# Gather packing factor, weight-ring depth, and two-phase storage for expert indices and gates

A Trainium2 kernel in raw Bass, reviewed for correctness before it was run.

## The reference

~~~python
import jax, jax.numpy as jnp
from jax import lax
import numpy as np
D_MODEL = 1024
BATCH = 1
SEQ = 256
DEPTH = 2
N_A_LAYERS = DEPTH // 2
N_B_LAYERS = DEPTH - N_A_LAYERS
EPS = 1e-6
HG_EXPAND = 128
HG_HEADS = D_MODEL // HG_EXPAND
HG_DK = D_MODEL // HG_HEADS
HG_DV = D_MODEL // HG_HEADS
HG_CHUNK = 64
DIL_GROUPS = ((128, 1), (512, 4), (2048, 16))
N_GROUPS = len(DIL_GROUPS)
HEAD_DIM = 128
KV_PER_GROUP = 2
Q_PER_KV = 2
Q_WIDTH = N_GROUPS * KV_PER_GROUP * Q_PER_KV * HEAD_DIM
KV_WIDTH = N_GROUPS * KV_PER_GROUP * HEAD_DIM
ATT_OUT_WIDTH = KV_PER_GROUP * Q_PER_KV * HEAD_DIM
ROT_DIM = HEAD_DIM // 4
ROPE_THETA = 500000.0
Q_BLOCK = 128
PEER_HEADS = 8
PEER_TOPK = 16
N_KEYS = 128
N_EXPERTS = N_KEYS * N_KEYS
PEER_DKEY = 256
PEER_CHUNK = 128
kernel_name = "yoco_hgrn2_dilated_attn_peer"
def rmsnorm(x, g):
    xf = x.astype(jnp.float32)
    y = xf * lax.rsqrt(jnp.mean(xf * xf, axis=-1, keepdims=True) + EPS)
    return (y * g.astype(jnp.float32)).astype(x.dtype)
def rope_partial(x, pos):
    half = ROT_DIM // 2
    inv = ROPE_THETA ** (-jnp.arange(half, dtype=jnp.float32) * 2.0 / ROT_DIM)
    ang = pos.astype(jnp.float32)[:, None] * inv[None, :]
    ang = ang.reshape((1, pos.shape[0]) + (1,) * (x.ndim - 3) + (half,))
    cos, sin = jnp.cos(ang), jnp.sin(ang)
    xr = x[..., :ROT_DIM].astype(jnp.float32)
    x1, x2 = xr[..., :half], xr[..., half:]
    rot = jnp.concatenate([x1 * cos - x2 * sin, x2 * cos + x1 * sin], axis=-1)
    return jnp.concatenate([rot.astype(x.dtype), x[..., ROT_DIM:]], axis=-1)
def hgrn2_mixer(h, norm_g, w_in, lb, out_g, w_out):
    B, S, _ = h.shape
    nc = S // HG_CHUNK
    xn = rmsnorm(h, norm_g)
    q, fr, i, g = jnp.split(xn @ w_in, 4, axis=-1)
    q = jax.nn.silu(q.astype(jnp.float32))
    f = lb + (1.0 - lb) * jax.nn.sigmoid(fr.astype(jnp.float32))
    k = 1.0 - f
    logf = jnp.log(f)
    def to_chunks(t, d):
        return t.astype(jnp.float32).reshape(B, nc, HG_CHUNK, HG_HEADS, d).transpose(1, 0, 3, 2, 4)
    qc, kc, gc = to_chunks(q, HG_DK), to_chunks(k, HG_DK), to_chunks(logf, HG_DK)
    vc = to_chunks(i, HG_DV)
    causal = jnp.tril(jnp.ones((HG_CHUNK, HG_CHUNK), dtype=bool))
    def step(state, inp):
        qt, kt, vt, gt = inp
        b = jnp.cumsum(gt, axis=-2)
        inter = jnp.einsum('bhcd,bhde->bhce', qt * jnp.exp(b), state)
        diff = b[:, :, :, None, :] - b[:, :, None, :, :]
        decay = jnp.exp(jnp.where(causal[None, None, :, :, None], diff, -jnp.inf))
        scores = jnp.einsum('bhid,bhijd,bhjd->bhij', qt, decay, kt)
        intra = jnp.einsum('bhij,bhje->bhie', scores, vt)
        b_last = b[:, :, -1:, :]
        new_state = jnp.exp(b_last[:, :, 0, :])[..., None] * state + jnp.einsum(
            'bhjd,bhje->bhde', kt * jnp.exp(b_last - b), vt)
        return new_state, inter + intra
    s0 = jnp.zeros((B, HG_HEADS, HG_DK, HG_DV), jnp.float32)
    _, o = lax.scan(step, s0, (qc, kc, vc, gc))
    o = o.transpose(1, 0, 3, 2, 4).reshape(B, S, HG_HEADS, HG_DV)
    o = rmsnorm(o, out_g) * jax.nn.silu(g.astype(jnp.float32).reshape(B, S, HG_HEADS, HG_DV))
    return o.reshape(B, S, D_MODEL).astype(h.dtype) @ w_out
def shared_kv(h, kv_norm, w_kv, k_norm):
    B, S, _ = h.shape
    pos = jnp.arange(S)
    k, v = jnp.split(rmsnorm(h, kv_norm) @ w_kv, 2, axis=-1)
    k = k.reshape(B, S, N_GROUPS, KV_PER_GROUP, HEAD_DIM)
    v = v.reshape(B, S, N_GROUPS, KV_PER_GROUP, HEAD_DIM)
    k = rope_partial(rmsnorm(k, k_norm), pos)
    return k, v
def dilated_attention(h, k, v, norm_g, w_q, q_norm, w_o):
    B, S, _ = h.shape
    pos = jnp.arange(S)
    q = (rmsnorm(h, norm_g) @ w_q).reshape(B, S, N_GROUPS, KV_PER_GROUP, Q_PER_KV, HEAD_DIM)
    q = rope_partial(rmsnorm(q, q_norm), pos)
    scale = HEAD_DIM ** -0.5
    def block(s0):
        t = s0 + jnp.arange(Q_BLOCK)
        qb = lax.dynamic_slice_in_dim(q, s0, Q_BLOCK, axis=1)
        outs, lses = [], []
        for gi, (w, d) in enumerate(DIL_GROUPS):
            m = jnp.arange(w // d + 1)
            idx = t[:, None] - d * m[None, :]
            valid = idx >= 0
            idxc = jnp.maximum(idx, 0)
            kg = jnp.take(k[:, :, gi], idxc, axis=1)
            vg = jnp.take(v[:, :, gi], idxc, axis=1)
            s = jnp.einsum('bqkrd,bqmkd->bqkrm', qb[:, :, gi], kg).astype(jnp.float32) * scale
            s = jnp.where(valid[None, :, None, None, :], s, -jnp.inf)
            lse = jax.nn.logsumexp(s, axis=-1)
            p = jnp.exp(s - lse[..., None])
            o = jnp.einsum('bqkrm,bqmkd->bqkrd', p.astype(vg.dtype), vg)
            outs.append(o.astype(jnp.float32))
            lses.append(lse)
        alpha = jax.nn.softmax(jnp.stack(lses, axis=0), axis=0)
        comb = jnp.sum(alpha[..., None] * jnp.stack(outs, axis=0), axis=0)
        return comb.astype(h.dtype)
    starts = jnp.arange(S // Q_BLOCK) * Q_BLOCK
    o = lax.map(block, starts)
    o = jnp.moveaxis(o, 0, 1).reshape(B, S, ATT_OUT_WIDTH)
    return o @ w_o
def peer(h, norm_g, w_q, sub_keys, u, v):
    B, S, D = h.shape
    T = B * S
    half = PEER_DKEY // 2
    xn = rmsnorm(h, norm_g).reshape(T, D)
    q = (xn @ w_q).reshape(T, PEER_HEADS, PEER_DKEY)
    s1 = jnp.einsum('thd,nd->thn', q[..., :half], sub_keys[0]).astype(jnp.float32)
    s2 = jnp.einsum('thd,nd->thn', q[..., half:], sub_keys[1]).astype(jnp.float32)
    v1, i1 = lax.top_k(s1, PEER_TOPK)
    v2, i2 = lax.top_k(s2, PEER_TOPK)
    cand = (v1[..., :, None] + v2[..., None, :]).reshape(T, PEER_HEADS, PEER_TOPK * PEER_TOPK)
    cs, ci = lax.top_k(cand, PEER_TOPK)
    e1 = jnp.take_along_axis(i1, ci // PEER_TOPK, axis=-1)
    e2 = jnp.take_along_axis(i2, ci % PEER_TOPK, axis=-1)
    experts = (e1 * N_KEYS + e2).reshape(T, PEER_HEADS * PEER_TOPK)
    gates = jax.nn.softmax(cs, axis=-1).reshape(T, PEER_HEADS * PEER_TOPK)
    def chunk(args):
        xc, ec, gc = args
        uc = jnp.take(u, ec, axis=0)
        z = jnp.einsum('td,ted->te', xc, uc).astype(jnp.float32)
        act = jax.nn.gelu(z) * gc
        vc = jnp.take(v, ec, axis=0)
        return jnp.einsum('te,ted->td', act.astype(vc.dtype), vc)
    nch = T // PEER_CHUNK
    out = lax.map(chunk, (xn.reshape(nch, PEER_CHUNK, D),
                          experts.reshape(nch, PEER_CHUNK, -1),
                          gates.reshape(nch, PEER_CHUNK, -1)))
    return out.reshape(B, S, D).astype(h.dtype)
def setup_inputs(seed: int = 0) -> dict:
    key = jax.random.key(seed)
    ks = jax.random.split(key, 20)
    nrm = jax.random.normal
    D = D_MODEL
    return {
        "x": nrm(ks[0], (BATCH, SEQ, D), jnp.float32),
        "hgrn_norm": 1.0 + 0.02 * nrm(ks[1], (N_A_LAYERS, D), jnp.float32),
        "hgrn_w_in": nrm(ks[2], (N_A_LAYERS, D, 4 * D), jnp.float32) * D ** -0.5,
        "hgrn_lb_logits": 0.1 * nrm(ks[3], (N_A_LAYERS + 1, D), jnp.float32),
        "hgrn_out_norm": 1.0 + 0.02 * nrm(ks[4], (N_A_LAYERS, HG_DV), jnp.float32),
        "hgrn_w_out": nrm(ks[5], (N_A_LAYERS, D, D), jnp.float32) * D ** -0.5,
        "kv_norm": 1.0 + 0.02 * nrm(ks[6], (D,), jnp.float32),
        "w_kv": nrm(ks[7], (D, 2 * KV_WIDTH), jnp.float32) * D ** -0.5,
        "k_norm": 1.0 + 0.02 * nrm(ks[8], (HEAD_DIM,), jnp.float32),
        "attn_norm": 1.0 + 0.02 * nrm(ks[9], (N_B_LAYERS, D), jnp.float32),
        "w_q": nrm(ks[10], (N_B_LAYERS, D, Q_WIDTH), jnp.float32) * D ** -0.5,
        "q_norm": 1.0 + 0.02 * nrm(ks[11], (N_B_LAYERS, HEAD_DIM), jnp.float32),
        "w_o": nrm(ks[12], (N_B_LAYERS, ATT_OUT_WIDTH, D), jnp.float32) * ATT_OUT_WIDTH ** -0.5,
        "ffn_norm": 1.0 + 0.02 * nrm(ks[13], (DEPTH, D), jnp.float32),
        "peer_w_q": nrm(ks[14], (DEPTH, D, PEER_HEADS * PEER_DKEY), jnp.float32) * D ** -0.5,
        "peer_sub_keys": nrm(ks[15], (DEPTH, 2, N_KEYS, PEER_DKEY // 2), jnp.float32) * (PEER_DKEY // 2) ** -0.5,
        "peer_u": nrm(ks[16], (DEPTH, N_EXPERTS, D), jnp.float32) * D ** -0.5,
        "peer_v": nrm(ks[17], (DEPTH, N_EXPERTS, D), jnp.float32) * PEER_HEADS ** -0.5,
    }
def reference(x, hgrn_norm, hgrn_w_in, hgrn_lb_logits, hgrn_out_norm, hgrn_w_out,
              kv_norm, w_kv, k_norm, attn_norm, w_q, q_norm, w_o,
              ffn_norm, peer_w_q, peer_sub_keys, peer_u, peer_v):
    lbs = jnp.cumsum(jax.nn.softmax(hgrn_lb_logits.astype(jnp.float32), axis=0), axis=0)
    h = x
    k_sh, v_sh = None, None
    for layer in range(DEPTH):
        if layer < N_A_LAYERS:
            h = h + hgrn2_mixer(h, hgrn_norm[layer], hgrn_w_in[layer], lbs[layer],
                                hgrn_out_norm[layer], hgrn_w_out[layer]).astype(h.dtype)
        else:
            if layer == N_A_LAYERS:
                k_sh, v_sh = shared_kv(h, kv_norm, w_kv, k_norm)
            j = layer - N_A_LAYERS
            h = h + dilated_attention(h, k_sh, v_sh, attn_norm[j], w_q[j],
                                      q_norm[j], w_o[j]).astype(h.dtype)
        h = h + peer(h, ffn_norm[layer], peer_w_q[layer], peer_sub_keys[layer],
                     peer_u[layer], peer_v[layer]).astype(h.dtype)
    return h
_drawn_inputs = setup_inputs
def setup_inputs(seed=0):
    import zlib
    import numpy as np
    out = dict(_drawn_inputs(seed))
    spreads = {}
    factors = {'kv_norm': 5.058, 'k_norm': 6.104, 'attn_norm': 7.297, 'q_norm': 6.089}
    for name, (base, spread) in spreads.items():
        noise = np.random.default_rng([zlib.crc32(name.encode()), seed]).standard_normal(out[name].shape)
        drawn = base * np.exp(spread * noise) if base else spread * noise
        out[name] = __import__('jax').numpy.asarray(drawn.astype(out[name].dtype))
    for name, factor in factors.items():
        out[name] = (out[name] * factor).astype(out[name].dtype)
    return out
~~~

## The kernel before

This version passed the check below.

Parts that the change does not touch are left out, as marked.

~~~python
import concourse.bass as bass
from concourse import mybir
from contextlib import ExitStack
F32 = mybir.dt.float32
U32 = mybir.dt.uint32
U8 = mybir.dt.uint8
ALU = mybir.AluOpType
ACT = mybir.ActivationFunctionType
AX = mybir.AxisListType
P = 128
D = 1024
KT_D = D // P
TILES = 2
EPS = 1e-6
HG_HEADS = D // P
LEVELS = 7
HALF = P // 2
HD = 128
N_GROUPS, KV_PER_GROUP, Q_PER_KV = 3, 2, 2
NQH = N_GROUPS * KV_PER_GROUP * Q_PER_KV
NKH = N_GROUPS * KV_PER_GROUP
NJH = KV_PER_GROUP * Q_PER_KV
HALF_ROT = HD // 8
HEADS = 8
TOPK = 16
PART = 2
PARTS = ((0, 1), (1, 1), (2, 2), (4, 2), (6, 2))
N_KEYS = 128
N_EXPERTS = N_KEYS * N_KEYS
PHASES = 4
RING = 8
GROUPS = TOPK // RING
ROUNDS = HEADS * GROUPS
SLOTS = HEADS * TOPK
WRING = 3
CHUNK = 2048
PACK = 4
TOK = P // PACK
GELU_CUBE = 0.044715
GELU_SCALE = 0.7978845608028654
LOWEST = -3.0e38
EARLY, LATER, LATE = 3, 7, 3
ROW_LINKS = 4
PIECES = (((0, 512, 2, 0), (512, 256, 1, 512), (768, 256, 1, 0)), ((0, 512, 1, 0), (512, 512, 1, 512)))
RSQRT_SEED = float(0x5F3759DF)
W_IN, W_OUT, W_KV, W_Q, W_O, W_P0, W_P1, W_END = 0, 16, 20, 26, 32, 34, 42, 50
LAYER_ROWS = ((*range(W_IN, W_KV), *range(W_P0, W_P1)), (*range(W_KV, W_P0), *range(W_P1, W_END)))
LENT, AHEAD = 7, 3
LENT_FIRST = W_KV
LENT_OF = (RING // 2, LENT - RING // 2)
def place_chunks():
    rows, homes, ringed, kept = [], [], [], []
    for layer, t in ((0, 0), (0, 1), (1, 0), (1, 1)):
        for m, row in enumerate(LAYER_ROWS[layer]):
            n = len(rows)
            if m == len(LAYER_ROWS[layer]) - 1:
                homes.append(("kept", layer))
                kept.append(n)
            elif (layer, t) == (0, 0) and m >= LENT_FIRST:
                homes.append(("lent", m - LENT_FIRST))
            elif (layer, t) == (0, 1) and m < AHEAD:
                homes.append(("ahead", m))
            else:
                homes.append(("ring", len(ringed)))
                ringed.append(n)
            rows.append(row)
    return rows, homes, ringed, kept
CHUNKS, HOMES, RINGED, KEPT = place_chunks()
GAIN_ROWS = 5
ROW_HG, ROW_KV, ROW_ATT, ROW_F0, ROW_F1 = range(GAIN_ROWS)
GAIN_HG = GAIN_KV = 0
GAIN_F0 = GAIN_F1 = 1
GAIN_ATT = 2
PLANS = {
    0: ["R", "Rm", "R", "Rm", "R", "Rm"] + ["m"] * 9 + [""],
    1: ["R", "Rm", "R", "Rm", "Rm", "Rm"] + ["m"] * 9 + [""],
    2: ["R", "Rm", "R", "Rm", "Rm", "Rm"] + ["m"] * 9 + [""],
    3: ["R", "R", "R", "R", "R", "R"],
}
class Chain:
    def __init__(self, engine, sem):
        self.engine, self.sem, self.n, self.base, self.step = engine, sem, 0, 0, None
    def tick(self, ins):
        self.n += 1
        ins.then_inc(self.sem, 1)
# ... lines 86 to 91 left out
        assert self.n == self.per, self.n
        self.base, self.n, self.step = self.base + count * self.per, 0, None
def later_half(a, level):
    return a.rearrange("p (b s w) -> p b s w", s=2, w=P >> level)[:, :, 1, :]
class Count:
    def __init__(self):
        self.chunks = 0
        self.banks = 0
        self.parts = 0
        self.alone = -1
        self.transposes = 0
        self.normed = 0
        self.pairs = 0
        self.met = {}
    def next(self, name, n=1):
        self.met[name] = self.met.get(name, 0) + n
        return self.met[name]
def build(nc, x_d, wall_d, gains_d, lb_d, headg_d, rope_d, amask_d, lmask_d, ident_d, iota_d, skt_d,
          u_d, v_d, out_d):
    ctx = ExitStack()
    with ctx:
        def sb(name, shape, dt=F32):
            return ctx.enter_context(nc.sbuf_tensor(name, shape, dt))
        def sem(name):
            return ctx.enter_context(nc.semaphore(name))
        u_ring = sb("u_ring", [P, RING, D])
        v_ring = sb("v_ring", [P, RING, D])
        lent = [ring[:, 2 * n:2 * n + 2, :].rearrange("p r d -> p (r d)") for ring in (u_ring, v_ring)
                for n in range(RING // 2)][0:LENT]
        kept = sb("kept", [P, CHUNK])
        w_ring = sb("w_ring", [P, WRING, CHUNK])
        h = sb("h", [P, TILES, D])
        xp = sb("xp", [P, D])
        xrep = sb("xrep", [P, PACK, D])
        xn = sb("xn", [P, D])
        xT = sb("xT", [P, KT_D, P])
        gains = sb("gains", [P, 3, D])
        headg = sb("headg", [P, 3, HD])
        lbl = sb("lbl", [P, 2, HG_HEADS])
        lb_a = sb("lb_a", [P, HG_HEADS])
        lb_b = sb("lb_b", [P, HG_HEADS])
        rope = sb("rope", [P, TILES, 2, HALF_ROT])
        lmask = sb("lmask", [P, LEVELS + 1, P], U8)
        ident = sb("ident", [P, P])[:, :]
        stack = sb("stack", [P, TOK])[:, :]
        iota = sb("iota", [P, TOPK])
        ones = sb("ones", [P, P])
        skt = sb("skt", [P, 2, 2, N_KEYS])
        idx_all = sb("idx_all", [P, PHASES * SLOTS], U32)
        gate_all = sb("gate_all", [P, PHASES * SLOTS])
        arena = sb("arena", [P, 12 * D])
        def part(first, size):
            return arena[:, first:first + size]
        qT, kT, bT, eT, qe, ke, gi, raw, on, sT, vi, state = (part(n * D, D) for n in range(12))
        keyT = part(0, NKH * TILES * P).rearrange("p (n t) -> p n t", n=NKH)
        val = part(1536, TILES * NKH * HD).rearrange("p (t n) -> p t n", t=TILES)
        amask = part(6912, 1152)
        rp = part(3072, 4 * NQH * HALF_ROT).rearrange("p (m n r) -> p m n r", m=4, n=NQH)
        ks = part(4608, NKH * HD)
        qs = part(5376, NQH * HD)
        sq = part(10240, 1536)
        qhT = part(10240, NQH * P).rearrange("p (n t) -> p n t", n=NQH)
        pr = part(8192, 768)
        prT = part(8960, 768).rearrange("p (n t) -> p n t", n=6)
        oat = part(9728, 512)
        qpT = [part(first, 2048).rearrange("p (n t) -> p n t", n=2 * HEADS) for first in (4096, 4608)]
        ahead = [part(first, CHUNK) for first in (6144, 0, 2048)]
        s_all = part(8192, 2048).rearrange("p (n a k) -> p n a k", n=HEADS, a=2)
        ms = sb("ms", [P, 16])
        rs = sb("rs", [P, 16])
        rt = sb("rt", [P, 16])
        hr = sb("hr", [P, 1])
        xr = sb("xr", [P, TILES])
        den = sb("den", [P, 4])
        nmx = sb("nmx", [P, 4])
        tv = sb("tv", [P, PART, 2, TOPK])
        ti = sb("ti", [P, PART, 2, TOPK], U32)
        tif = sb("tif", [P, PART, 2, TOPK])
        cand = sb("cand", [P, PART, TOPK * TOPK])
        cs = sb("cs", [P, PART, TOPK])
        ci = sb("ci", [P, PART, TOPK], U32)
        ab = sb("ab", [P, PART, 2, TOPK], U32)
        abf = sb("abf", [P, PART, 2, TOPK])
        hot = xn[:, :].rearrange("p (m n) -> p m n", n=TOPK)
        ef = sb("ef", [P, PART, 2, TOPK])
        flat = sb("flat", [P, 2, PART * TOPK])
        gsum = sb("gsum", [P, PART])
        z = sb("z", [P, TOPK])
        zi = sb("zi", [P, TOPK])
        ez = sb("ez", [P, TOPK])
        gz = sb("gz", [P, TOPK])
        act_w = sb("act_w", [P, TOPK])
        diag = sb("diag", [P, RING, TOK])
        def pb(name, width):
            return ctx.enter_context(nc.psum_tensor(name, [P, width], F32))
        acc = pb("acc", D)
        bank = [pb("bank0", 512), pb("bank1", 512)]
        tr = pb("tr", D)
# ... lines 190 to 194 left out
        gain_in = sem("gain_in")
        w_in = [sem(f"w_in{r}") for r in range(WRING)]
        lent_in = [sem("lent_in_u"), sem("lent_in_v")]
        lent_free = sem("lent_free")
# ... lines 199 to 241 left out
        PHASE_OF = [(0, 0), (0, 1), (1, 0), (1, 1)]
# ... lines 243 to 245 left out
        def run(rows_of, mixer, route):
# ... lines 247 to 250 left out
            for parts[0] in side(0):
                pass
            for phase in range(PHASES):
                following = side(phase + 1) if phase + 1 < PHASES else iter(())
                plan = PLANS[phase]
                for done, kinds in enumerate(plan):
                    rows_of(phase, done, done + 1)
                    for kind in kinds:
                        if kind == "R":
                            next(parts[phase])
                        else:
                            parts[phase + 1] = next(following)
                if len(plan) < ROUNDS:
                    rows_of(phase, len(plan), ROUNDS - GROUPS)
                    rows_of(phase, ROUNDS - GROUPS, ROUNDS)
                assert next(following, None) is None and next(parts[phase], None) is None
        @block.sync
        def _(sp):
# ... lines 269 to 271 left out
            for dst, src in (gain(GAIN_HG, ROW_HG), (ident, ident_d), (lbl[:, :, :], lb_d)):
                sp.dma_start(dst, src).then_inc(consts_in, 16)
            sp.sem_inc(w_used, WRING)
            def load(n):
                src = wall_d[CHUNKS[n]]
                kind, at = HOMES[n]
                if kind == "ring":
                    if at >= WRING:
                        sp.wait_ge(w_used, WRING + RINGED[at - WRING] + 1)
                    sp.dma_start(w_ring[:, at % WRING, :], src).then_inc(w_in[at % WRING], 16)
                elif kind == "lent":
                    sp.dma_start(lent[at], src).then_inc(lent_in[2 * at // RING], 16)
                elif kind == "ahead":
                    sp.dma_start(ahead[at], src).then_inc(ahead_in, 16)
                elif n in KEPT[0::2]:
                    if n > KEPT[0]:
                        sp.wait_ge(w_used, WRING + KEPT[1] + 1)
                    sp.dma_start(kept[:, :], src).then_inc(kept_in, 16)
            def stream(first, count):
                for n in range(first, first + count):
                    load(n)
            stream(0, WRING)
            for dst, src in ((on, lmask_d), (headg[:, :, :], headg_d), gain(GAIN_F0, ROW_F0), (skt[:, :, :, :], skt_d),
                             (iota[:, :], iota_d), (h[:, 1, :], x_d[1]), gain(GAIN_ATT, ROW_ATT)):
                sp.dma_start(dst, src).then_inc(later_in, 16)
            stream(WRING, W_OUT - WRING)
            stream(LENT_FIRST, RING // 2)
            stream(W_OUT, W_KV - W_OUT)
            stream(LENT_FIRST + RING // 2, RING // 2)
            at = LENT_FIRST + RING
            sp.wait_ge(arena_free, 1)
            stream(at, len(LAYER_ROWS[0]))
            at += len(LAYER_ROWS[0])
            sp.wait_ge(mixed, TILES)
            for dst, src in ((amask, amask_d), gain(GAIN_KV, ROW_KV), (rope[:, :, :, :], rope_d)):
                sp.dma_start(dst, src).then_inc(late_in, 16)
            for t in range(TILES):
                stream(at, W_P0 - W_KV)
                at += W_P0 - W_KV
                if t == 0:
                    sp.wait_ge(acc_read, 1)
                    dst, src = gain(GAIN_F1, ROW_F1)
                    sp.dma_start(dst, src).then_inc(gain_in, 16)
                stream(at, W_END - W_P1)
                at += W_END - W_P1
            assert at == len(CHUNKS)
            sp.wait_ge(acc_read, PHASES - 1)
            sp.dma_start(out_d[0], h[:, 0, :]).then_inc(stored, 16)
            for c in range(2):
                s = slice(c * 512, (c + 1) * 512)
                sp.wait_ge(acc_read, PHASES + c)
                sp.dma_start(out_d[1, :, s], h[:, 1, s]).then_inc(stored, 16)
            sp.wait_ge(stored, 16 * 3)
        @block.gpsimd
        def _(pool):
            nc.gpsimd.memset(qe, 0.0).then_inc(cleared, 1)
            nc.gpsimd.memset(sT, 0.0).then_inc(cleared, 1)
            pool.sem_inc(u_used, RING)
            pool.sem_inc(v_used, 1 + RING)
            def fetch(ring, table, arrived, n, r):
                slot = n * RING + r
                chunk = r // 2 + (RING // 2 if ring is v_ring else 0)
                if n == 0 and chunk < LENT:
                    pool.wait_ge(lent_free, chunk + 1)
                if ring is u_ring:
                    pool.wait_ge(u_used, slot + 1)
                else:
                    pool.wait_ge(v_used, slot + 2)
                nc.gpsimd.indirect_dma_start(
                    out=ring[:, r, :], out_offset=None, in_=table,
                    in_offset=bass.IndirectOffsetOnAxis(ap=idx_all[:, slot:slot + 1], axis=0)).then_inc(arrived[r], 16)
            for n in range(PHASES * ROUNDS):
                if n % GROUPS == 0:
                    pool.wait_ge(idx_ready, n // GROUPS + 1)
                for r in range(RING):
                    fetch(u_ring, u_d, u_in, n, r)
                for r in range(RING):
                    fetch(v_ring, v_d, v_in, n, r)
        @block.vector
        def _(dve):
            V = nc.vector
            chain = Chain(dve, dve_side)
            rows = Chain(dve, dve_rows)
            link, tick = chain.link, chain.tick
            count = Count()
            def tt(out, a, b, op):
                return V.tensor_tensor(out, a, b, op)
            def wait_next(sem, n=1):
                dve.wait_ge(sem, count.next(sem.name, n))
            def over(ap, n):
                return ap.unsqueeze(2).to_broadcast([P, ap.shape[1], n])
            def rsqrt(n, count_of):
                y, m, t = rs[:, 0:n], ms[:, 0:n], rt[:, 0:n]
                link(V.tensor_scalar(m, m, 1.0 / count_of, EPS, ALU.mult, ALU.add))
                link(V.tensor_scalar(t.bitcast(U32), m.bitcast(U32), 1, None, ALU.logical_shift_right))
                tick(V.tensor_scalar(y.bitcast(U32), t.bitcast(U32), -1.0, RSQRT_SEED, ALU.mult, ALU.add))
                link(V.tensor_scalar(m, m, -0.5, None, ALU.mult))
                for _ in range(3):
                    if n == 1:
                        link(V.scalar_tensor_tensor(out=t, in0=y, scalar=m, in1=y, op0=ALU.mult, op1=ALU.mult))
                    else:
                        link(tt(t, y, y, ALU.mult))
                        link(tt(t, t, m, ALU.mult))
                    link(V.scalar_tensor_tensor(out=y, in0=t, scalar=1.5, in1=y, op0=ALU.add, op1=ALU.mult))
            def token_rsqrt(t):
                link(V.scalar_tensor_tensor(out=xn[:, :], in0=h[:, t, :], scalar=1.0, in1=h[:, t, :],
                                            op0=ALU.mult, op1=ALU.mult, accum_out=ms[:, 0:1]))
                rsqrt(1, D)
            def head_rsqrt(src, n):
                link(V.tensor_reduce(ms[:, 0:n], src.rearrange("p (n e) -> p n e", n=n), AX.X, ALU.add))
                rsqrt(n, HD)
            def scale_gain(t, gain, dst, scale):
                link(V.scalar_tensor_tensor(out=dst, in0=h[:, t, :], scalar=scale, in1=gains[:, gain, :],
                                            op0=ALU.mult, op1=ALU.mult))
                count.transposes += 1
                count.normed = count.transposes
                dve.sem_inc(to_transpose, 1)
            def ask():
                dve.sem_inc(argument, 1)
# ... lines 391 to 410 left out
            def hgrn(t):
# ... lines 412 to 415 left out
                if t == 0:
                    lower_bound()
                    link(V.tensor_reduce(stack, ident.rearrange("p (c m) -> p m c", c=PACK), AX.X, ALU.add))
                    dve.sem_inc(stack_ready, 1)
                count.banks += 1
# ... lines 421 to 598 left out
            def key_part(p):
                lo, heads = PARTS[p]
                if p < 3:
                    wait_next(projected)
                pairs = [(n, a) for n in range(heads) for a in range(2)]
                sc = lambda m: s_all[:, lo + m[0], m[1], :]
                first = lambda a, m: a[:, m[0], m[1], 0:8]
                last = lambda a, m: a[:, m[0], m[1], 8:16]
                each([lambda m: V.max(first(tv, m), sc(m))], pairs)
                each([lambda m: V.max_index(first(ti, m), first(tv, m), sc(m)),
                      lambda m: V.match_replace(sc(m), first(tv, m), sc(m), LOWEST)], pairs)
                each([lambda m: V.max(last(tv, m), sc(m))], pairs)
                each([lambda m: V.max_index(last(ti, m), last(tv, m), sc(m))], pairs)
                for n in range(heads):
                    tick(tt(cand[:, n, :].rearrange("p (a b) -> p a b", a=TOPK), over(tv[:, n, 0, :], TOPK),
                            tv[:, n, 1:2, :].to_broadcast([P, TOPK, TOPK]), ALU.add))
                link(V.tensor_copy(tif[:, 0:heads, :, :], ti[:, 0:heads, :, :]))
            def pair_part(phase, p):
                layer, t = PHASE_OF[phase]
                lo, heads = PARTS[p]
                dve.wait_ge(transposed, count.normed)
                hot_n = hot[:, 0:2 * heads * TOPK, :]
                each([lambda n: V.max(cs[:, n, 0:8], cand[:, n, :])], range(heads))
                each([lambda n: V.max_index(ci[:, n, 0:8], cs[:, n, 0:8], cand[:, n, :]),
                      lambda n: V.match_replace(cand[:, n, :], cs[:, n, 0:8], cand[:, n, :], LOWEST)], range(heads))
                each([lambda n: V.max(cs[:, n, 8:16], cand[:, n, :])], range(heads))
                m = heads * TOPK
                g3 = flat[:, 1, 0:m].rearrange("p (n k) -> p n k", n=heads)
                tick(tt(g3, cs[:, 0:heads, :], cs[:, 0:heads, 0:1].to_broadcast([P, heads, TOPK]), ALU.subtract))
                each([lambda n: V.max_index(ci[:, n, 8:16], cs[:, n, 8:16], cand[:, n, :])], range(heads))
                ask()
                tick(V.tensor_scalar(ab[:, 0:heads, 0, :], ci[:, 0:heads, :], 4, None, ALU.logical_shift_right))
                link(V.tensor_scalar(ab[:, 0:heads, 1, :], ci[:, 0:heads, :], TOPK - 1, None, ALU.bitwise_and))
                link(V.tensor_copy(abf[:, 0:heads, :, :], ab[:, 0:heads, :, :]))
                link(tt(hot_n, over(abf[:, 0:heads, :, :].rearrange("p n a k -> p (n a k)"), TOPK),
                        iota[:, :].unsqueeze(1).to_broadcast([P, 2 * heads * TOPK, TOPK]), ALU.is_equal))
                h4 = hot_n.rearrange("p (m k) n -> p m k n", k=TOPK)
                link(tt(h4, h4, tif[:, 0:heads, :, :].rearrange("p n a k -> p (n a) k").unsqueeze(2)
                        .to_broadcast([P, 2 * heads, TOPK, TOPK]), ALU.mult))
                link(V.tensor_reduce(ef[:, 0:heads, :, :].rearrange("p n a k -> p (n a k)"), hot_n, AX.X, ALU.add))
                link(V.scalar_tensor_tensor(out=flat[:, 0, 0:m].rearrange("p (n k) -> p n k", n=heads), in0=ef[:, 0:heads, 0, :],
                                            scalar=float(N_KEYS), in1=ef[:, 0:heads, 1, :],
                                            op0=ALU.mult, op1=ALU.add))
                tick(V.tensor_scalar(flat[:, 0, 0:m], flat[:, 0, 0:m], float(layer * N_EXPERTS), None, ALU.add))
                answer()
                link(V.tensor_reduce(gsum[:, 0:heads], g3, AX.X, ALU.add))
                link(V.reciprocal(gsum[:, 0:heads], gsum[:, 0:heads]))
                link(V.scalar_tensor_tensor(out=g3, in0=g3, scalar=0.5, in1=over(gsum[:, 0:heads], TOPK), op0=ALU.mult,
                                            op1=ALU.mult))
                dve.sem_inc(slots_ready, 1)
                count.parts += 1
                turned = bank[count.banks % 2]
                count.banks += 1
                dve.wait_ge(slots_turned, count.parts)
                first = phase * SLOTS + lo * TOPK
                V.tensor_copy(idx_all[:, first:first + m], turned[:, 0:m]).then_inc(idx_ready, heads)
                link(V.tensor_copy(gate_all[:, first:first + m], turned[:, m:2 * m]))
                dve.sem_inc(bank_read, 1)
            def route(phase):
                layer, t = PHASE_OF[phase]
                if phase == TILES:
                    dve.wait_ge(gain_in, 16)
                for first, width, of, _ in PIECES[layer]:
                    s = slice(first, first + width)
                    count.chunks += of
                    dve.wait_ge(w_used, WRING + count.chunks)
                    hc = h[:, t, s]
                    link(tt(hc, hc, bank[count.banks % 2][:, 0:width], ALU.add))
                    dve.sem_inc(bank_read, 1)
                    count.banks += 1
                    link(tt(xp[:, s], hc, gains[:, (GAIN_F0, GAIN_F1)[layer], s], ALU.mult))
                    count.transposes += 1
                    dve.sem_inc(to_transpose, 1)
                count.normed = count.transposes
                dve.sem_inc(mixed, 1)
                token_rsqrt(t)
                link(V.tensor_copy(xr[:, t:t + 1], rs[:, 0:1]))
                dve.sem_inc(factor_ready, 1)
                yield
                dve.wait_ge(transposed, count.normed)
                link(V.tensor_scalar(xp[:, :], xp[:, :], xr[:, t:t + 1], None, ALU.mult))
                dve.sem_inc(xn_ready, 1)
                count.chunks += 8
                count.banks += 5
                key_part(0)
                pair_part(phase, 0)
                count.banks += 3
                yield
                key_part(1)
                pair_part(phase, 1)
                count.banks += 2
                yield rest(phase)
            def rest(phase):
                for p in range(2, len(PARTS)):
                    key_part(p)
                    yield
                    pair_part(phase, p)
                    yield
            def mixer(phase):
                layer, t = PHASE_OF[phase]
                return (attention if layer else hgrn)(t)
            def gather(phase, lo, hi):
                layer, t = PHASE_OF[phase]
                first = phase * ROUNDS + lo
                def round_of(i, n):
                    at = lambda per, value: value if i is None else i * (GROUPS * per) + value
                    g = (lo + n) % GROUPS
                    c = slice(g * RING, (g + 1) * RING)
                    for r in range(RING):
                        if lo + n == 0 and r < PACK:
                            dve.wait_ge(rep_read, PACK * phase + r + 1)
                        dve.wait_ge(u_in[r], at(16, 16 * (first + n + 1)))
                        V.scalar_tensor_tensor(out=u_ring[:, r, :], in0=u_ring[:, r, :], scalar=1.0, in1=xrep[:, r % PACK, :],
                                               op0=ALU.mult, op1=ALU.mult,
                                               accum_out=z[:, g * RING + r:g * RING + r + 1]).then_inc(u_used, 1)
                    dve.wait_ge(u_used, at(RING, RING + (first + n + 1) * RING))
                    gate = (first + n) * RING
                    gate = gate_all[:, gate:gate + RING] if i is None else gate_all[:, bass.ds(i * (GROUPS * RING) + gate, RING)]
                    rows.tick(tt(gz[:, c], gate, z[:, c], ALU.mult))
                    rows.link(tt(zi[:, c], z[:, c], z[:, c], ALU.mult))
                    rows.link(V.tensor_scalar(zi[:, c], zi[:, c], GELU_CUBE, 1.0, ALU.mult, ALU.add))
                    rows.link(tt(zi[:, c], zi[:, c], z[:, c], ALU.mult))
                    dve.sem_inc(zi_ready, 1)
                    dve.wait_ge(ez_ready, at(1, first + n + 1))
                    V.scalar_tensor_tensor(out=act_w[:, c], in0=ez[:, c], scalar=1.0, in1=gz[:, c], op0=ALU.add,
                                           op1=ALU.mult).then_inc(act_ready, 1)
                if hi - lo > GROUPS:
                    with dve.Fori(0, (hi - lo) // GROUPS) as i:
                        rows.enter(i, ROW_LINKS * GROUPS)
                        for n in range(GROUPS):
                            round_of(i, n)
                    rows.leave((hi - lo) // GROUPS)
                else:
                    for n in range(hi - lo):
                        round_of(None, n)
                if hi == ROUNDS and phase + 1 == PHASES:
                    dve.wait_ge(acc_done, phase + 1)
                    for c in range(2):
                        s = slice(c * 512, (c + 1) * 512)
                        link(V.tensor_copy(h[:, t, s], acc[:, s]))
                        dve.sem_inc(acc_read, 1)
            level_buffers = ((qe, ke), (xn[:, :], raw))
            link(V.memset(ones[:, :], 1.0))
            dve.wait_ge(x_in, 16)
            run(gather, mixer, route)
        @block.scalar
        def _(act):
            A = nc.scalar
            chain = Chain(act, act_side)
            link, tick = chain.link, chain.tick
            count = Count()
            def wait_next(sem, n=1):
                act.wait_ge(sem, count.next(sem.name, n))
            def give(out, in_, func, **more):
                wait_next(argument)
                link(A.activation(out, in_, func, **more))
                act.sem_inc(value, 1)
            def take_transposes(*copies):
                count.transposes += 1
                act.wait_ge(transposed, count.transposes)
                for n, (dst, src) in enumerate(copies):
                    (link if n == len(copies) - 1 else tick)(A.activation(dst, src, ACT.Copy))
                act.sem_inc(transposes_read, 1)
            def take_width(dst):
                take_transposes(*((dst[:, 4 * c:4 * c + 4, :].rearrange("p n t -> p (n t)"), tr[:, c * 512:(c + 1) * 512])
                                  for c in range(2)))
            def take_bank(chunks, *moves):
                count.chunks += chunks
                act.wait_ge(w_used, WRING + count.chunks)
                source = bank[count.banks % 2]
                for n, (dst, first, width, func, scale) in enumerate(moves):
# ... lines 770 to 911 left out
            def mixer(phase):
                layer, t = PHASE_OF[phase]
                return (attention if layer else hgrn)(t)
            def gather(phase, lo, hi):
                first = phase * ROUNDS + lo
                def round_of(i, n):
                    at = lambda per, value: value if i is None else i * (GROUPS * per) + value
                    g = (lo + n) % GROUPS
                    c = slice(g * RING, (g + 1) * RING)
                    if lo + n == 0:
                        if phase == 0:
                            act.wait_ge(stack_ready, 1)
                        act.wait_ge(u_used, RING + SLOTS * phase)
                        for m in range(PACK):
                            act.wait_ge(rep_full, PACK * phase + m + 1)
                            source = (scp, tr)[m % 2]
                            A.activation(xrep[:, m, :], source[:, :], ACT.Copy).then_inc(rep_read, 1)
                    if phase and lo + n == 0:
                        earlier = PHASE_OF[phase - 1][1]
                        act.wait_ge(acc_done, phase)
# ... lines 932 to 937 left out
                    for r in range(RING):
                        act.wait_ge(v_used, at(RING, (first + n) * RING + r + 2))
                        A.activation(diag[:, r, :], stack, ACT.Copy,
                                     scale=act_w[:, g * RING + r:g * RING + r + 1]).then_inc(diag_ready, 1)
                if hi - lo > GROUPS:
                    with act.Fori(0, (hi - lo) // GROUPS) as i:
                        for n in range(GROUPS):
                            round_of(i, n)
                else:
                    for n in range(hi - lo):
                        round_of(None, n)
            act.wait_ge(consts_in, 16 * EARLY)
# ... lines 950 to 952 left out
        def _(pe):
            M = nc.tensor.matmul
# ... lines 955 to 985 left out
            def turn_slots(p):
                m = 2 * PARTS[p][1] * TOPK // PACK
                pe.wait_ge(bank_read, count.banks)
                out = take_turn()
                count.alone = count.banks
                wait_next(slots_ready)
                heads = PARTS[p][1]
                x = flat[:, :, 0:heads * TOPK].rearrange("p a (q s) -> p a q s", s=PACK)
                y = out[:, 0:PACK * m].rearrange("p (a q c) -> p a q c", a=2, c=PACK)
                for c in range(PACK):
                    for s in range(PACK):
                        ins = M(by_token(y, s)[:, :, :, c], by_column(ident, c), x[:, :, :, s], start=True, stop=True)
                ins.then_inc(slots_turned, 1)
            def by_column(a, c):
                return a[:, c * TOK:(c + 1) * TOK]
            def replicate(m):
                for s in (slice(0, 512), slice(512, D)):
                    for g in range(PACK):
                        ins = M(by_token((scp, tr)[m % 2], g)[:, s], by_column(ident, m), xp[:, s], start=True, stop=True)
                ins.then_inc(rep_full, 1)
            def next_chunk():
# ... lines 1007 to 1009 left out
                if kind == "ring":
                    pe.wait_ge(w_in[at % WRING], 16 * (at // WRING + 1))
                    return w_ring[:, at % WRING, :]
                if kind == "lent":
                    pe.wait_ge(lent_in[2 * at // RING], 16 * LENT_OF[2 * at // RING])
# ... lines 1015 to 1025 left out
            def lent_read(chunks):
                pe.wait_ge(w_used, WRING + LENT_FIRST + chunks)
                pe.sem_inc(lent_free, 1)
            def project(turns, across):
# ... lines 1030 to 1046 left out
            def hgrn(t):
# ... lines 1048 to 1070 left out
                for level in range(0, LEVELS + 1, 2):
# ... lines 1072 to 1075 left out
                    yield
                gate = take_turn()
                project_chunk(gate, 0)
                if t > 0:
                    pe.wait_ge(state_read, 1)
# ... lines 1081 to 1090 left out
                count.next(projected.name, 2)
                project_chunk(gate, 1)
                if t == 0:
                    wait_next(to_transpose)
# ... lines 1095 to 1235 left out
            level_buffers = ((qe, ke), (xn[:, :], raw))
            def gather(phase, lo, hi):
                layer, t = PHASE_OF[phase]
                first = phase * ROUNDS + lo
                halves = [slice(0, 512), slice(512, D)]
                def round_of(i, n):
                    at = lambda per, value: value if i is None else i * (GROUPS * per) + value
                    last = hi == ROUNDS and n == hi - lo - 1
                    for q in range(0, RING, PACK):
                        for half, s in enumerate(halves):
                            for r in range(q, q + PACK):
                                if half == 0:
                                    pe.wait_ge(diag_ready, at(RING, (first + n) * RING + r + 1))
                                    pe.wait_ge(v_in[r], at(16, 16 * (first + n + 1)))
                                ins = M(by_token(acc, r % PACK)[:, s], diag[:, r, :], v_ring[:, r, s], start=False,
                                        stop=last and q + PACK == RING)
                                if half == 1:
                                    ins.then_inc(v_used, 1)
                if lo == 0:
                    for m in range(2, PACK):
                        pe.wait_ge(rep_read, PACK * phase + m - 1)
                        replicate(m)
                    pe.wait_ge(rep_read, PACK * (phase + 1))
                    pe.wait_ge(mixed, phase + 1)
                    pe.wait_ge(state_read, 1)
                    if phase:
                        pe.wait_ge(acc_read, phase)
                    for s in halves:
                        M(acc[:, s], ident, h[:, t, s], start=True, stop=False)
                if hi - lo > GROUPS:
                    with pe.Fori(0, (hi - lo) // GROUPS) as i:
                        for n in range(GROUPS):
                            round_of(i, n)
                else:
                    for n in range(hi - lo):
                        round_of(None, n)
                if hi == ROUNDS:
                    pe.wait_ge(v_used, 1 + RING + SLOTS * (phase + 1))
                    pe.sem_inc(acc_done, 1)
            pe.wait_ge(consts_in, 16 * EARLY)
            run(gather, mixer, route)
def kernel(**inputs):
# ... lines 1278 to 1285 left out
    pq = get["peer_w_q"]
    w_q, w_f, w_rest = np.split(get["hgrn_w_in"][0], [D, 2 * D], axis=1)
    wall = np.concatenate([chunks(np.concatenate([w_f, w_q, w_rest], 1), D), chunks(get["hgrn_w_out"][0], D), chunks(get["w_kv"], D),
                           chunks(get["w_q"][0], D), chunks(get["w_o"][0], 512), chunks(pq[0], D), chunks(pq[1], D)])
# ... lines 1290 to 1314 left out
    for name, a in dict(
# ... lines 1316 to 1320 left out
        args.append(nc.dram_tensor(f"in_{name}", a.shape, mb.dt.from_np(a.dtype), kind="ExternalInput").ap())
    args.append(nc.dram_tensor("out_0", (TILES, P, D), mb.dt.float32, kind="ExternalOutput").ap())
# ... lines 1323 to 1326 left out
~~~

## The change

The change packs the expert gather two slots at a time instead of four, so each gathered column serves 64 tokens with two slots each and only two replicated copies of the normalised activations are kept. The SBUF released by the smaller `xrep` pays for a fourth slot in the weight ring, which lets weight chunks be prefetched further ahead. `idx_all` and `gate_all` shrink to two phases and are addressed by phase parity, which pays for the wider `diag` and `stack`.

~~~diff
--- before.py
+++ after.py
@@ -31,11 +31,11 @@
 RING = 8
 GROUPS = TOPK // RING
 ROUNDS = HEADS * GROUPS
 SLOTS = HEADS * TOPK
-WRING = 3
+WRING = 4
 CHUNK = 2048
-PACK = 4
+PACK = 2
 TOK = P // PACK
 GELU_CUBE = 0.044715
 GELU_SCALE = 0.7978845608028654
 LOWEST = -3.0e38
@@ -136,10 +136,10 @@
         stack = sb("stack", [P, TOK])[:, :]
         iota = sb("iota", [P, TOPK])
         ones = sb("ones", [P, P])
         skt = sb("skt", [P, 2, 2, N_KEYS])
-        idx_all = sb("idx_all", [P, PHASES * SLOTS], U32)
-        gate_all = sb("gate_all", [P, PHASES * SLOTS])
+        idx_all = sb("idx_all", [P, 2 * SLOTS], U32)
+        gate_all = sb("gate_all", [P, 2 * SLOTS])
         arena = sb("arena", [P, 12 * D])
         def part(first, size):
             return arena[:, first:first + size]
         qT, kT, bT, eT, qe, ke, gi, raw, on, sT, vi, state = (part(n * D, D) for n in range(12))
@@ -338,9 +338,9 @@
                 else:
                     pool.wait_ge(v_used, slot + 2)
                 nc.gpsimd.indirect_dma_start(
                     out=ring[:, r, :], out_offset=None, in_=table,
-                    in_offset=bass.IndirectOffsetOnAxis(ap=idx_all[:, slot:slot + 1], axis=0)).then_inc(arrived[r], 16)
+                    in_offset=bass.IndirectOffsetOnAxis(ap=idx_all[:, slot % (2 * SLOTS):slot % (2 * SLOTS) + 1], axis=0)).then_inc(arrived[r], 16)
             for n in range(PHASES * ROUNDS):
                 if n % GROUPS == 0:
                     pool.wait_ge(idx_ready, n // GROUPS + 1)
                 for r in range(RING):
@@ -649,9 +649,9 @@
                 count.parts += 1
                 turned = bank[count.banks % 2]
                 count.banks += 1
                 dve.wait_ge(slots_turned, count.parts)
-                first = phase * SLOTS + lo * TOPK
+                first = phase % 2 * SLOTS + lo * TOPK
                 V.tensor_copy(idx_all[:, first:first + m], turned[:, 0:m]).then_inc(idx_ready, heads)
                 link(V.tensor_copy(gate_all[:, first:first + m], turned[:, m:2 * m]))
                 dve.sem_inc(bank_read, 1)
             def route(phase):
@@ -711,9 +711,9 @@
                         V.scalar_tensor_tensor(out=u_ring[:, r, :], in0=u_ring[:, r, :], scalar=1.0, in1=xrep[:, r % PACK, :],
                                                op0=ALU.mult, op1=ALU.mult,
                                                accum_out=z[:, g * RING + r:g * RING + r + 1]).then_inc(u_used, 1)
                     dve.wait_ge(u_used, at(RING, RING + (first + n + 1) * RING))
-                    gate = (first + n) * RING
+                    gate = (phase % 2 * ROUNDS + lo + n) * RING
                     gate = gate_all[:, gate:gate + RING] if i is None else gate_all[:, bass.ds(i * (GROUPS * RING) + gate, RING)]
                     rows.tick(tt(gz[:, c], gate, z[:, c], ALU.mult))
                     rows.link(tt(zi[:, c], z[:, c], z[:, c], ALU.mult))
                     rows.link(V.tensor_scalar(zi[:, c], zi[:, c], GELU_CUBE, 1.0, ALU.mult, ALU.add))
~~~

## The check

The check is the build for the chip, then a run in the instruction-level simulator with its race detector on. The run must end, and the outputs must be finite and agree with the reference within bounds. The ways it can end:

A. it passes
B. a data race: two accesses to the same memory (SBUF, PSUM or DRAM) that nothing orders, a PSUM bank conflict among them
C. a semaphore race: a wait that different increments can meet, or an increment or clear that is not ordered with a wait and can change what the wait sees
D. deadlock or hang: instructions wait on each other for ever, whether the build finds the cycle, the simulator stops, or the run times out
E. NaN or inf turns up in an output or on the way
F. wrong values: finite, but they differ from the reference by more than the check allows
G. a read of memory that was never written or still holds another tile's data, or an access out of bounds
H. the build refuses the kernel: no space, an operand or instruction that the hardware rules do not allow, or a check of the builder such as low-precision accumulation
I. the chip stops the program with an error

## The review, before the run

**SBUF space.** Per partition, `w_ring` gains 8192 B and `xrep` loses 8192 B. `diag` gains 1024 B and `stack` 128 B, while `idx_all` and `gate_all` lose 1024 B each. The net is −896 B. The visible tensors total about 211,700 B, and the Trainium skill's SBUF page puts the usable space at about 208 KiB (212,992 B). It fits.

**Packing layout.**
- `turn_slots` sends token block `c`, slot `q*PACK+s` to partitions `s*64..` and column `q*2+c`. One head gives 2·8·2 = 32 columns. All 128 partitions and columns `0:2m` are written before `slots_turned`.
- `r % PACK` equals `c`, because RING = 8 is a multiple of 2.
- `stack` is rebuilt from `ident` with `c=PACK`, so `diag` sums the two slots of a token into `by_token(acc, r % PACK)`. Output partitions start at 0 and 64, which are legal column tiles.
- There are still 128 columns per phase, so `SLOTS`, `u_used` and `v_used` keep their arithmetic.
- Every (block, half) of `acc` gets its stop in the last `q`. The seed matmul still starts all quadrants.

**Replication counts.** `range(2, PACK)` is now empty, so only copies 0 and 1 remain, issued in lines not shown. ACT waits `PACK * phase + m + 1` for two values of m and raises `rep_read` by two per phase. PE waits `PACK * (phase + 1)` and DVE waits up to the same total. `scp` and `tr` are therefore free before later matmuls, and `xp` has been read before the next route. Overwriting `xrep` is held by `act.wait_ge(u_used, RING + SLOTS * phase)`.

**Reuse of `idx_all`.** This is the main new hazard. `pair_part(2, 0)` writes columns 0–15 during phase 1, over indices that phase 0's DMAs read.
- U fetches: DVE has waited on `u_in[r]` for every phase 0 round.
- V fetches: PE waits on `v_in[r]`, then on `v_used`, then raises `acc_done`. ACT runs `act.wait_ge(acc_done, phase)` in round 0 of phase 1, ahead of the tanh whose completion DVE awaits in `dve.wait_ge(ez_ready, ...)`. DVE passes that wait before any mixer or route step of phase 2. All phase 0 DMAs have landed by then.
- Phase 3 over phase 1 repeats the chain with `acc_done` at 2.
- The two writes to a column are ordered through `idx_ready`, pool, DMA and `u_in`. Pool waits for `idx_ready` ≥ 17 before the first phase 2 fetch, so it cannot use an old index.

**Reuse of `gate_all`.** DVE both writes and reads it. Reads go through `rows.tick` followed by `rows.link` in the same round, and the overwrite comes over a phase later. The index `phase % 2 * ROUNDS + lo + n` matches the write base `phase % 2 * SLOTS`. In the phase 3 loop, lo = 6 and i ≤ 3 end the read at column 240 of 256.

**Weight ring.** Visible waits and increments use `WRING`. The fifth load waits for 4 + 1, meaning chunk 0 has been used. A slot's previous chunk has been used before its `w_in` semaphore is reissued, so two loads never share one in flight. The initial four loads need no wait, and the later constants go to fresh memory. No new wait is added, so no cycle appears.

**Least trusted place.** SP now runs one chunk further ahead. Before `sp.wait_ge(arena_free, 1)` it used to know that chunk 16 was consumed; now it knows only chunk 15. If the hidden `arena_free` signal did not cover every reader of `part(0..4096)` and `part(6144..8192)`, the `ahead` loads could race. The signal exists for exactly this purpose. `mixed` at 2 likewise covers `amask` and the `GAIN_KV` row, and the visible route buffers do not overlap `amask`.

**Numerics.** Each matmul now sums two slots instead of four, so only fp32 rounding moves. A near-tie in layer 1's top-k could flip, with a small gate.

Chances: A 85%, B 5%, C 1%, D 2%, E 1%, F 3%, G 1%, H 2%, I 0%.

Forecast: A

## The result

The version passed the check. It also gave the right result on a Trainium2 chip.

## An earlier try

An earlier version of this change was refused by the build:

~~~text
AssertionError: ran out of SBUF while allocating tensor diag (dt.float32[128, 8, 64]); need 2048B, have 1024B (base=228320, top=229344)
  line 1323, in kernel: build(nc, *args)
  line 184, in build: diag = sb("diag", [P, RING, TOK])
  line 114, in sb: return ctx.enter_context(nc.sbuf_tensor(name, shape, dt))
~~~

From that version to this one:

~~~diff
--- before.py
+++ after.py
@@ -131,20 +131,20 @@
         lb_a = sb("lb_a", [P, HG_HEADS])
         lb_b = sb("lb_b", [P, HG_HEADS])
         rope = sb("rope", [P, TILES, 2, HALF_ROT])
         lmask = sb("lmask", [P, LEVELS + 1, P], U8)
         ident = sb("ident", [P, P])[:, :]
         stack = sb("stack", [P, TOK])[:, :]
         iota = sb("iota", [P, TOPK])
         ones = sb("ones", [P, P])
         skt = sb("skt", [P, 2, 2, N_KEYS])
-        idx_all = sb("idx_all", [P, PHASES * SLOTS], U32)
-        gate_all = sb("gate_all", [P, PHASES * SLOTS])
+        idx_all = sb("idx_all", [P, 2 * SLOTS], U32)
+        gate_all = sb("gate_all", [P, 2 * SLOTS])
         arena = sb("arena", [P, 12 * D])
         def part(first, size):
             return arena[:, first:first + size]
         qT, kT, bT, eT, qe, ke, gi, raw, on, sT, vi, state = (part(n * D, D) for n in range(12))
         keyT = part(0, NKH * TILES * P).rearrange("p (n t) -> p n t", n=NKH)
         val = part(1536, TILES * NKH * HD).rearrange("p (t n) -> p t n", t=TILES)
         amask = part(6912, 1152)
         rp = part(3072, 4 * NQH * HALF_ROT).rearrange("p (m n r) -> p m n r", m=4, n=NQH)
         ks = part(4608, NKH * HD)
@@ -333,19 +333,19 @@
                 chunk = r // 2 + (RING // 2 if ring is v_ring else 0)
                 if n == 0 and chunk < LENT:
                     pool.wait_ge(lent_free, chunk + 1)
                 if ring is u_ring:
                     pool.wait_ge(u_used, slot + 1)
                 else:
                     pool.wait_ge(v_used, slot + 2)
                 nc.gpsimd.indirect_dma_start(
                     out=ring[:, r, :], out_offset=None, in_=table,
-                    in_offset=bass.IndirectOffsetOnAxis(ap=idx_all[:, slot:slot + 1], axis=0)).then_inc(arrived[r], 16)
+                    in_offset=bass.IndirectOffsetOnAxis(ap=idx_all[:, slot % (2 * SLOTS):slot % (2 * SLOTS) + 1], axis=0)).then_inc(arrived[r], 16)
             for n in range(PHASES * ROUNDS):
                 if n % GROUPS == 0:
                     pool.wait_ge(idx_ready, n // GROUPS + 1)
                 for r in range(RING):
                     fetch(u_ring, u_d, u_in, n, r)
                 for r in range(RING):
                     fetch(v_ring, v_d, v_in, n, r)
         @block.vector
         def _(dve):
@@ -644,19 +644,19 @@
                 link(V.tensor_reduce(gsum[:, 0:heads], g3, AX.X, ALU.add))
                 link(V.reciprocal(gsum[:, 0:heads], gsum[:, 0:heads]))
                 link(V.scalar_tensor_tensor(out=g3, in0=g3, scalar=0.5, in1=over(gsum[:, 0:heads], TOPK), op0=ALU.mult,
                                             op1=ALU.mult))
                 dve.sem_inc(slots_ready, 1)
                 count.parts += 1
                 turned = bank[count.banks % 2]
                 count.banks += 1
                 dve.wait_ge(slots_turned, count.parts)
-                first = phase * SLOTS + lo * TOPK
+                first = phase % 2 * SLOTS + lo * TOPK
                 V.tensor_copy(idx_all[:, first:first + m], turned[:, 0:m]).then_inc(idx_ready, heads)
                 link(V.tensor_copy(gate_all[:, first:first + m], turned[:, m:2 * m]))
                 dve.sem_inc(bank_read, 1)
             def route(phase):
                 layer, t = PHASE_OF[phase]
                 if phase == TILES:
                     dve.wait_ge(gain_in, 16)
                 for first, width, of, _ in PIECES[layer]:
                     s = slice(first, first + width)
@@ -706,19 +706,19 @@
                     c = slice(g * RING, (g + 1) * RING)
                     for r in range(RING):
                         if lo + n == 0 and r < PACK:
                             dve.wait_ge(rep_read, PACK * phase + r + 1)
                         dve.wait_ge(u_in[r], at(16, 16 * (first + n + 1)))
                         V.scalar_tensor_tensor(out=u_ring[:, r, :], in0=u_ring[:, r, :], scalar=1.0, in1=xrep[:, r % PACK, :],
                                                op0=ALU.mult, op1=ALU.mult,
                                                accum_out=z[:, g * RING + r:g * RING + r + 1]).then_inc(u_used, 1)
                     dve.wait_ge(u_used, at(RING, RING + (first + n + 1) * RING))
-                    gate = (first + n) * RING
+                    gate = (phase % 2 * ROUNDS + lo + n) * RING
                     gate = gate_all[:, gate:gate + RING] if i is None else gate_all[:, bass.ds(i * (GROUPS * RING) + gate, RING)]
                     rows.tick(tt(gz[:, c], gate, z[:, c], ALU.mult))
                     rows.link(tt(zi[:, c], z[:, c], z[:, c], ALU.mult))
                     rows.link(V.tensor_scalar(zi[:, c], zi[:, c], GELU_CUBE, 1.0, ALU.mult, ALU.add))
                     rows.link(tt(zi[:, c], zi[:, c], z[:, c], ALU.mult))
                     dve.sem_inc(zi_ready, 1)
                     dve.wait_ge(ez_ready, at(1, first + n + 1))
                     V.scalar_tensor_tensor(out=act_w[:, c], in0=ez[:, c], scalar=1.0, in1=gz[:, c], op0=ALU.add,
                                            op1=ALU.mult).then_inc(act_ready, 1)
~~~

## Which parts matter

Each of these was run through the same check:

- the change without its part at lines 35 to 37 (from `WRING = 3`) of the kernel before: passed the check
- the change without its part at lines 140 to 141 (from `idx_all = sb("idx_all", [P, PHASES * SLOTS], U32)`) of the kernel before: was refused by the build ("AssertionError: ran out of SBUF while allocating tensor diag (dt.float32[128, 8, 64]); need 2048B, have 1024B (base=228320, top=229344) /   line 1323, in kernel: build(nc, *args) /   line 184, in build: diag = sb("diag", [P, RING, TOK])")
- the change without its part at lines 342 to 342 (from `in_offset=bass.IndirectOffsetOnAxis(ap=idx_all[:, slot:slot + 1], axis`) of the kernel before: was refused by the build ("IndexError: slice (Some(256), Some(257), None) for dimension 1 is out of range [0, 256] for [128, 256] /   line 1323, in kernel: build(nc, *args) /   line 325, in build: @block.gpsimd")

## Why

The change has three linked parts: `PACK` goes from 4 to 2, `WRING` goes from 3 to 4, and `idx_all` and `gate_all` keep two phases.

**Space.** The two halved buffers pay for the wider `diag`.
- The earlier try kept both at `PHASES * SLOTS` columns. The build stopped at `diag` with "need 2048B, have 1024B (base=228320, top=229344)". Leaving out only the two declarations gives the same refusal.
- Each buffer falls from 2048 B to 1024 B, so `diag` now starts 2048 B lower. It ends at 228320, with 1024 B to spare.
- `w_ring` gains 8192 B and `xrep` loses 8192 B, so those two cancel. What had to be paid for was 1024 B in `diag` and 128 B in `stack`.

**Addresses.** Every access to the smaller buffers must use the same fold.
- DVE writes at `first = phase % 2 * SLOTS + lo * TOPK`. Pool reads at `slot % (2 * SLOTS)`. The gate read uses `(phase % 2 * ROUNDS + lo + n) * RING`.
- Since `ROUNDS * RING` equals `SLOTS` (16·8 = 128), all three name the same column.
- With the fold left out of the Pool read, the build refuses slice 256:257 of a 256-column tensor. A slip that stayed in range, such as the wrong parity in the gate read, would raise no such error: the read would take gates of another phase, or columns not yet written (not run).

**Reuse two phases later.** The first two heads of phase 2 are written over columns of phase 0 while phase 1 gathers; the other six follow during phase 2.
- In phase 1 the plan calls `rows_of` before any mixer or route step, so DVE has finished round 0 of phase 1 first.
- In that round DVE waits for `ez_ready` to reach 17. ACT has earlier passed `act.wait_ge(acc_done, phase)`.
- PE raises `acc_done` after `v_used` reaches `1 + RING + SLOTS * (phase + 1)`, and it waited on `v_in` before each of those matmuls. The V fetches of phase 0 have therefore landed. The U fetches are covered by DVE's own `u_in` waits.
- In the other direction, Pool waits for `idx_ready` ≥ 17 before round 32, so it cannot use phase 0's index.
- The run without lines 35 to 37 keeps `PACK = 4` and `WRING = 3` with the two-phase buffers, and it passed. The reuse therefore holds apart from the new packing. Buffers with room for one phase only were not run.

**Packing.** The transposed matrix puts token block `c` and slot `q*PACK+s` at the 64 partitions from `s*64` and column `q*2+c`.
- The row product uses `xrep[:, r % PACK, :]` and the accumulation uses `by_token(acc, r % PACK)`, so both agree with `c`.
- `range(2, PACK)` is empty, and the visible `rep_read` waits all scale with `PACK`. A literal 4 for `PACK` in PE's `PACK * (phase + 1)` wait would ask for 4 where phase 0 raises 2, and would starve it (not run).

**Weight ring.** The load, the ring index and the `w_in` wait all use `WRING`, as does the initial `sp.sem_inc(w_used, WRING)`. The `w_used` thresholds move together.

**Not settled.** `PACK` and `WRING` were not tried separately. The increment of `ez_ready`, the first two `replicate` calls and the raising of `arena_free` stand in lines left out. The passing run shows that they sufficed, but not by what margin.

## On a chip

This version was run on a Trainium2 chip and gave the right result, which the result states, so correctness is not left to the simulator alone. Whether the deeper ring and the two-way packing save time is not shown by any run.

## The review in hindsight

The forecast was right. The deciding step was the reuse of `idx_all`. The review followed the V fetches through `v_in`, `v_used`, `acc_done` and `ez_ready` to the DVE write for phase 2, and then followed the reverse order through `idx_ready` ≥ 17. The run that kept the small buffers with the old packing and ring depth supports that chain.

On space, the net of −896 B against a version that had passed was enough by itself, and it agrees with the build's figures from the earlier try. The estimate of about 211,700 B for the total was not needed.

The place named as least trusted, the `ahead` loads behind `arena_free`, depends on lines left out. The review said so and gave the race only a small chance, which was fair.

## What to carry to other kernels

When a buffer that held every phase is cut to two, list every read and write of it and check that each uses the same fold: here one missed fold was refused by the build. Then find the wait that proves the last reader of the old phase is done before the first write of the phase two later, fetches in progress included. For space, start from a version known to fit and add up the differences, including tensors that widen indirectly, as `diag` did when the pack factor fell.
